# A change to a kernel

A Trainium2 kernel in raw Bass. Each change is traced through the code before it is run; then its result is given, and at the end why.

## The inputs

From the reference program:

~~~python
D_MODEL = 1024
BATCH = 1
SEQ = 512
DEPTH = 2
DEC_BATCH = 8
DEC_SEQ = 4
PAST_LEN = 1024
PAGE_SIZE = 128
N_MIXERS = 2
N_SSM_LAYERS = (DEPTH + 1) // 2
N_ATTN_LAYERS = DEPTH // 2
SSM_GROUP = 16
SSM_GROUPS = D_MODEL // SSM_GROUP
SSM_STATE = 64
SWA_GROUPS = ((128, 1), (512, 4), (2048, 16))
N_SWA_GROUPS = len(SWA_GROUPS)
SWA_HEADS = 8
SWA_HEAD_DIM = 64
SWA_WIDTH = SWA_HEADS * SWA_HEAD_DIM
Q_BLOCK = 128
N_MEM = 256
MEM_HEADS = 4
MEM_HEAD_DIM = D_MODEL // MEM_HEADS
D_FF = -(-8 * D_MODEL // (3 * 256)) * 256
RMS_EPS = 1e-6
LOG_STEP_MIN = math.log(1e-3)
LOG_STEP_MAX = math.log(1e-1)
kernel_name = 'hybrid_s5_dilated_swa_memxattn_step'
~~~

The reference program's inputs, by name, type and shape:

~~~text
x_prompt: float32 [1, 512, 1024]
x_sample: float32 [8, 4, 1024]
mem_prompt: float32 [1, 256, 1024]
state_ssm_re: float32 [1, 8, 64, 64]
state_ssm_im: float32 [1, 8, 64, 64]
cache_swa0_k: float32 [1, 8, 128, 8, 64]
cache_swa0_v: float32 [1, 8, 128, 8, 64]
cache_swa1_k: float32 [1, 8, 512, 8, 64]
cache_swa1_v: float32 [1, 8, 512, 8, 64]
cache_swa2_k: float32 [1, 8, 1024, 8, 64]
cache_swa2_v: float32 [1, 8, 1024, 8, 64]
cache_mem_k: float32 [2, 8, 256, 4, 256]
cache_mem_v: float32 [2, 8, 256, 4, 256]
norm_mix_g: float32 [2, 1024]
norm_mem_g: float32 [2, 1024]
norm_memin_g: float32 [2, 1024]
norm_ffn_g: float32 [2, 1024]
ssm_lambda_re: float32 [1, 64, 64]
ssm_lambda_im: float32 [1, 64, 64]
ssm_b_re: float32 [1, 64, 64, 16]
ssm_b_im: float32 [1, 64, 64, 16]
ssm_c_re: float32 [1, 64, 16, 64]
ssm_c_im: float32 [1, 64, 16, 64]
ssm_d: float32 [1, 1024]
ssm_log_step: float32 [1, 64]
ssm_w_glu: float32 [1, 1024, 1024]
ssm_b_glu: float32 [1, 1024]
attn_w_qkv: float32 [1, 1024, 4608]
attn_q_norm_g: float32 [1, 3, 64]
attn_k_norm_g: float32 [1, 3, 64]
attn_w_o: float32 [1, 512, 1024]
mem_w_q: float32 [2, 1024, 1024]
mem_w_kv: float32 [2, 1024, 2048]
mem_q_norm_g: float32 [2, 256]
mem_k_norm_g: float32 [2, 256]
mem_w_o: float32 [2, 1024, 1024]
ffn_w_in: float32 [2, 1024, 5632]
ffn_w_out: float32 [2, 2816, 1024]
~~~

## The kernel

This version passes the check below. Parts that the changes do not touch are left out, as marked.

~~~python
from contextlib import ExitStack
import numpy as np
import concourse.bass as bass
from concourse import mybir
F32 = mybir.dt.float32
F32R = mybir.dt.float32r
I32 = mybir.dt.int32
ALU = mybir.AluOpType
ACT = mybir.ActivationFunctionType
AX = mybir.AxisListType.X
P = 128
D = 1024
KT = D // P
SEQ, DB, DS = 512, 8, 4
NS = DB * DS
T = SEQ + NS
HT = T // 2
# ... lines 18 to 23 left out
NB, BG = 4, 8
FF = 2816
FT = FF // P
SH, SD, SW = 8, 64, 512
NG = 3
RUNIT = 256
EPS = 1e-6
BIG = -1e30
UW = 11 * RUNIT
def hybrid_step(nc, a, o):
    with ExitStack() as ctx:
        names = {}
        def S(name):
            if name not in names:
                names[name] = ctx.enter_context(nc.semaphore(name))
            return names[name]
        class Lane:
            def __init__(self, eng, own):
                self.e, self.own, self.n, self.last = eng, own, {}, None
            def did(self, ins, sem=None):
                sem = sem or self.own
                ins.then_inc(S(sem), 1)
                self.n[sem] = self.n.get(sem, 0) + 1
                self.last = (sem, self.n[sem])
            def settle(self):
                if self.last:
                    self.e.wait_ge(S(self.last[0]), self.last[1])
            def need(self, sem, value):
                self.e.wait_ge(S(sem), value)
# ... lines 53 to 56 left out
        def rounded(name, buf, n, first=0):
            return nc.alloc_sbuf_tensor_at(name, [P, n], F32R, offset=at[buf] + 4 * first)
        ps = ctx.enter_context(nc.psum_tensor("ps", [P, 8, 512], F32))
# ... lines 60 to 64 left out
        hT = sb("hT", KT * T)[:].rearrange("p (k t) -> p k t", k=KT)
        ring = sb("ring", 2 * UW)
# ... lines 67 to 71 left out
        AR = 26944
        arena = sb("arena", AR)
# ... lines 74 to 81 left out
        items, units = {}, {}
# ... lines 83 to 109 left out
        def fill(pe, key):
            n = items[key]
            if n >= 8:
                pe.wait_ge(S(f"bank_free{n % 8}"), n // 8)
            return ps[:, n % 8, :]
        def filled(key, ins):
            ins.then_inc(S(f"bank_full{items[key] % 8}"), 1)
        def full(L, key):
            n = items[key]
            L.e.wait_ge(S(f"bank_full{n % 8}"), n // 8 + 1)
            return ps[:, n % 8, :]
# ... lines 121 to 124 left out
        def landed(e, key):
            n = items[key]
            e.wait_ge(S(f"bank_free{n % 8}"), n // 8 + 1)
        def uslot(key, kt):
            n = units[key]
            return ring[:, (n % 2) * UW:(n % 2) * UW + kt * RUNIT].rearrange("p (k c) -> p k c", k=kt)
        def uready(pe, key):
            n = units[key]
            pe.wait_ge(S(f"w_full{n % 2}"), wcount(n))
# ... lines 134 to 432 left out
        def sp_x8(sp, pas, k):
# ... lines 434 to 436 left out
            if n > NB:
                sp.wait_ge(S("x8_used"), n - NB)
# ... lines 439 to 472 left out
        def vec(L):
# ... lines 474 to 496 left out
            def cmul(or_, oi, ar, ai, br, bi, t1, t2):
                tt(t1, ar, br, ALU.mult)
                tt(t2, ai, bi, ALU.mult, dep=False)
                tt(or_, t1, t2, ALU.subtract)
# ... lines 501 to 596 left out
        def v_bbar(L):
# ... lines 598 to 610 left out
            L.tt(fi, fi, t2, ALU.subtract)
# ... lines 612 to 620 left out
        def v_decay(L):
# ... lines 622 to 624 left out
            def square():
# ... lines 626 to 628 left out
                L.tt(cs, t1, t2, ALU.subtract)
# ... lines 630 to 632 left out
        def v_rotations(L, j0, j1):
            cs, sn, t1, t2, t3 = [prm[:, i] for i in (6, 5, 7, 8, 9)]
            def square():
# ... lines 636 to 638 left out
                L.tt(cs, t1, t2, ALU.subtract)
# ... lines 640 to 652 left out
        def pool_qb(L, k):
            gs = slice(BG * k, BG * k + BG)
# ... lines 655 to 661 left out
            for q in range(2):
                g4 = slice(4 * q, 4 * q + 4)
                G4 = slice(BG * k + 4 * q, BG * k + 4 * q + 4)
# ... lines 665 to 672 left out
                L.did(g.tensor_tensor(QBr[:, g4], QBr[:, g4], t, ALU.subtract))
# ... lines 674 to 679 left out
        def v_ca(L, k):
            gs = slice(BG * k, BG * k + BG)
# ... lines 682 to 687 left out
            for t0, t1 in ((0, 5), (5, 9)):
# ... lines 689 to 694 left out
                L.tt(o0, o0, w, ALU.subtract)
# ... lines 696 to 698 left out
                L.did(nc.vector.scalar_tensor_tensor(out=o1.rearrange("p g t c -> p g (t c)"),
                                                     in0=o1.rearrange("p g t c -> p g (t c)"), scalar=-1.0,
                                                     in1=w.rearrange("p g t c -> p g (t c)"),
                                                     op0=ALU.mult, op1=ALU.subtract),
# ... lines 703 to 711 left out
        def a_norm8(L, k):
# ... lines 713 to 715 left out
            else:
                full(L, ("U", k - 1, 3))
            x8_ready(L.e, 1, k)
            for s in range(CH):
                L.did(nc.scalar.activation(ub[0:NCC, :, s, :], x8[0:NCC, s, :].rearrange("p (g c) -> p g c", g=16),
                                           ACT.Copy, scale=r8[0:NCC, s:s + 1]), "x8_used" if s == CH - 1 else None)
        def v_turned(L, k):
            if k == 1:
                L.need("mk_out", 16 * 4)
            for i in range(4):
                b = full(L, ("U", k, i))
                g0 = 16 * k + 4 * i
                free(L, ("U", k, i), nc.vector.tensor_tensor(
# ... lines 729 to 734 left out
        def v_states(L, k):
            gs = slice(BG * k, BG * k + BG)
# ... lines 737 to 759 left out
            for q in range(2):
                wr, wi = W[2 * q], W[2 * q + 1]
                g4 = slice(4 * q, 4 * q + 4)
                G4 = slice(BG * k + 4 * q, BG * k + 4 * q + 4)
# ... lines 764 to 770 left out
            L.tt(fi_, fi_, w2_, ALU.subtract)
# ... lines 772 to 781 left out
            L.tt(Sr[:, :, 1:], fr_, fi_, ALU.subtract)
# ... lines 783 to 787 left out
        def a_q(L, k):
            s = nc.scalar
            for i in (1, 3):
                b = full(L, ("Q", k, i))
                free(L, ("Q", k, i), s.activation(
                    Qt[:, i // 2, 4 * (i % 2):4 * (i % 2) + 4].rearrange("p g n -> p (g n)"), b[:, :], ACT.Copy))
        def a_taps(L, k):
            s = nc.scalar
            for i in range(4):
# ... lines 797 to 799 left out
                L.did(s.activation(Kp[i // 2][:, i % 2::2, 8 * GC:],
                                   b[0:GC, :].rearrange("p (g n) -> p g n", g=4)[:, :, GC:], ACT.Copy), "taps_copied")
# ... lines 802 to 809 left out
        def a_yT(L, k):
            s = nc.scalar
            for f in range(2):
                for q in range(2):
                    b = full(L, ("yT", k, f, q))
                    v4 = b[:, 0:4 * NCC].rearrange("p (s n) -> p s n", s=4)
                    ft = 2 * k + f
                    ins = s.activation(hT[:, ft, 0:SEQ].rearrange("p (c s) -> p s c", s=CH)[:, 4 * q:4 * q + 4],
                                       v4[:, :, 0:NC], ACT.Copy)
                    if q == 0:
                        free(L, ("yT", k, f, q), ins)
                    else:
                        L.did(ins)
                        free(L, ("yT", k, f, q), s.activation(
                            hT[:, ft, SEQ:].rearrange("p (b s) -> p s b", s=DS), v4[:, :, NC:], ACT.Copy))
        def a_stats_mem(L):
# ... lines 826 to 832 left out
            L.did(s.activation(scr[0:1, 0:1], epst[0:1], ACT.Copy), "mss_ready")
            L.need("mss_ms", 1)
            L.did(s.activation(mss[:, 8:10], mss[:, 8:10], ACT.Sqrt), "mss_sqrt")
        def a_stats8(L, k):
# ... lines 837 to 842 left out
            if k == NB - 1:
                L.settle()
                L.did(s.activation(scr[0:1, 0:1], epst[0:1], ACT.Copy), "ss8_ready")
# ... lines 846 to 894 left out
        def a_xT(L):
            for f in range(KT):
                b = full(L, ("xT", f))
                free(L, ("xT", f), nc.scalar.activation(xT[:, f, 0:SEQ], b[:, :], ACT.Copy))
            for q in range(2):
                b = full(L, ("xsT", q))
                free(L, ("xsT", q), nc.scalar.activation(xT[:, 4 * q:4 * q + 4, SEQ:],
                                                         b[:, 0:4 * NS].rearrange("p (f n) -> p f n", f=4), ACT.Copy))
        def pe_uq(pe, k):
            t = nc.tensor
            pe.wait_ge(S("x8_used"), k + 1)
            for i in range(4):
                b = fill(pe, ("U", k, i))
# ... lines 908 to 910 left out
                filled(("U", k, i), ins)
# ... lines 912 to 918 left out
        def pe_w(pe, k):
            t = nc.tensor
            for i in range(4):
                landed(pe, ("Q", k, i))
                landed(pe, ("U", k, i))
# ... lines 924 to 932 left out
        def pe_k(pe, k):
# ... lines 934 to 937 left out
            for i2 in range(2):
                b = [fill(pe, ("K", k, 2 * i2 + r)) for r in range(2)]
                for g in range(4):
                    gp = 4 * i2 + g
                    for j, ca in enumerate((CAr, CAi)):
                        for r in range(2):
                            q = slice(64 * r, 64 * r + 64)
# ... lines 945 to 948 left out
        def pe_y(pe, k, i2):
# ... lines 950 to 957 left out
            q = [slice(64 * r, 64 * r + 64) for r in range(2)]
# ... lines 959 to 979 left out
        def pe_yT(pe, k):
# ... lines 981 to 983 left out
            for f in range(2):
                for q in range(2):
                    b = fill(pe, ("yT", k, f, q))
                    for s in range(4):
                        ins = t.transpose(b[:, NCC * s:NCC * s + NCC],
                                          yb[0:NCC, 4 * q + s, P * f:P * f + P], ident[0:NCC, 0:NCC])
                    filled(("yT", k, f, q), ins)
        def v_final(L):
            m, w, w2 = [x.rearrange("p (g b) -> p g b", g=GP) for x in (tA[:, 0:256], tA[:, 256:512], tA[:, 512:768])]
            a4 = [apw[:, i, 4].unsqueeze(2).to_broadcast([P, GP, DB]) for i in range(2)]
            L.cmul(m, w2, h0[:, 0], h0[:, 1], a4[0], a4[1], w, tB[:, 0:256].rearrange("p (g b) -> p g b", g=GP))
            L.tt(ws[:, 0], ws[:, 0], m, ALU.add)
# ... lines 996 to 1001 stand in the diff
            free(L, ("fin", 1), nc.vector.tensor_copy(tA[:, 2 * P:6 * P], b[:, :]))
        def pe_final(pe):
            t = nc.tensor
            pe.wait_ge(S("fin_ready"), 1)
            b = fill(pe, ("fin", 0))
            for i in range(2):
                ins = t.transpose(b[0:GP, P * i:P * i + P], fst[:, i], ident[:])
            filled(("fin", 0), ins)
            b = fill(pe, ("fin", 1))
# ... lines 1011 to 1026 left out
        memT1 = arena[:, 4352:4352 + KT * NM].rearrange("p (f m) -> p f m", f=KT)
# ... lines 1028 to 1042 left out
        def pe_memkv(pe, l):
# ... lines 1044 to 1053 left out
            for j in range(8):
                b = fill(pe, ("kv", l, j))
                uready(pe, ("kv", l, j))
                w = uslot(("kv", l, j), KT)
# ... lines 1058 to 1068 left out
        def a_memkv(L, l):
# ... lines 1070 to 1072 left out
            for f2 in range(KT // 2):
                b = full(L, ("memT", l, f2))
                L.did(s.activation(mT(l)[:, 2 * f2], b[:, 0:256], ACT.Copy, scale=g_memin(l, 2 * f2)))
                free(L, ("memT", l, f2), s.activation(mT(l)[:, 2 * f2 + 1], b[:, 256:512], ACT.Copy,
                                                      scale=g_memin(l, 2 * f2 + 1)))
            for j in range(8):
                if l == 1 and j == 4:
                    a_tiles(L, "glu", 0, lambda m: g_mem(0, m))
                elif l == 0 and j == 5:
                    a_root8(L)
                b = full(L, ("kv", l, j))
                if j < 4:
                    if 4 * l + j > 0:
                        L.need("mk_ready", 4 * l + j)
                    free(L, ("kv", l, j), s.activation(kraw.rearrange("p c n -> p (c n)"), b[:, :], ACT.Copy))
# ... lines 1088 to 1095 left out
                else:
                    jj = j - 4
                    free(L, ("kv", l, j), s.activation(
                        mV[:, l, :, 256 * jj:256 * jj + 256], b[:, :].rearrange("p (c n) -> p c n", c=2), ACT.Copy))
        def v_memkv(L, l, between=()):
# ... lines 1101 to 1118 left out
        def load_resid(sp, w, name, nu, kt):
            for j in range(4):
                for s in range(nu):
                    load_unit(sp, w, (name, j, s), kt, slice(P * kt * s, P * kt * (s + 1)), cols(j))
        def pe_resid(pe, name, kt, src):
            for j in range(4):
                uready(pe, (name, j, 0))
                w = uslot((name, j, 0), kt)
                for m in range(2):
                    keys = [(name, 2 * j + m, h) for h in range(2)]
                    b = [fill(pe, key) for key in keys]
                    for k in range(kt):
                        last = [nc.tensor.matmul(b[h][:, 0:HT], w[:, k, P * m:P * m + P], src[:, k, half(h)],
                                                 start=(k == 0), stop=(k == kt - 1)) for h in range(2)]
                    for key, ins in zip(keys, last):
                        filled(key, ins)
        def v_resid(L, name, k, after=None, gain=None, late=0):
            for m in range(KT):
                for h in range(2):
                    b = full(L, (name, m, h))
                    free(L, (name, m, h), nc.vector.tensor_tensor(xT[:, m, half(h)], xT[:, m, half(h)], b[:, 0:HT],
# ... lines 1140 to 1152 left out
        def v_low(L, k, m, n, gain):
            L.need("h_hi", KT * (0, 1, None, 2, 3)[k] + n + 1)
            L.did(nc.vector.scalar_tensor_tensor(out=hlo[:, m], in0=xT[:, m], scalar=gain(m),
                                                 in1=h_home(k)[:, m].bitcast(F32), op0=ALU.mult, op1=ALU.subtract), "h_lo")
# ... lines 1157 to 1162 left out
        def a_square(L, name, k, m):
            if name == "glu":
# ... lines 1165 to 1171 left out
        def a_high(L, k, m, gain):
            L.did(nc.scalar.activation(h_home(k)[:, m], xT[:, m], ACT.Copy, scale=gain(m)), "h_hi")
        def a_tiles(L, name, k, gain, before=None, late=0):
            for m in range(KT):
# ... lines 1176 to 1178 left out
                if name == "glu" and m == 0:
                    full(L, ("glu", KT - 1, 1))
# ... lines 1181 to 1186 left out
        def pe_norm(pe, k):
            t = nc.tensor
            pe.wait_ge(S("ss_used"), (KT - 1) * (k + 1))
            for h in range(2):
                b = fill(pe, ("ssq", k, h))
                filled(("ssq", k, h), t.matmul(b[:, 0:HT], ones[:], rstd[:, half(h)], start=True, stop=True))
        def a_norm(L, k):
            for h in range(2):
                b = full(L, ("ssq", k, h))
                free(L, ("ssq", k, h), nc.scalar.activation(rstd[:, half(h)], b[:, 0:HT], ACT.Sqrt, bias=epst[:],
                                                            scale=1.0 / D))
        def v_norm(L, k):
            landed(L.e, ("ssq", k, 0))
            landed(L.e, ("ssq", k, 1))
            L.did(nc.vector.reciprocal(rstd[:], rstd[:]))
            L.settle()
        def v_floor(L, k):
            for h in range(2):
                b = full(L, ("ssq", k, h))
# ... lines 1206 to 1213 stand in the diff
                    if n >= 2:
                        L.need("x_glu", n - 1)
# ... lines 1216 to 1221 stand in the diff
                    L.tt(xT[:, m, half(h)], xT[:, m, half(h)], sgb[:, h, 0:HT], ALU.add, sem="x_glu")
        ACT0 = KT * T
        act = arena[:, ACT0:ACT0 + FT * T].rearrange("p (k t) -> p k t", k=FT)
        mK_r, mV_r = rounded("mKT_r", "mKT", 2 * KT * NM), rounded("mV_r", "mV", 2 * 2 * D)
        hhi = rounded("h_hi_r", "hT", KT * T)[:].rearrange("p (k t) -> p k t", k=KT)
        hlo = rounded("h_lo_r", "arena", KT * T)[:].rearrange("p (k t) -> p k t", k=KT)
        alo = rounded("act_lo_r", "arena", FT * T, ACT0)[:].rearrange("p (k t) -> p k t", k=FT)
        WS0 = ACT0 + FT * T
        WP = KT * RUNIT
        wsp = [rounded("w_parts0_r", "arena", 2 * WP, WS0)[:].rearrange("p (i n) -> p i n", i=2),
               rounded("w_parts1_r", "hT", 2 * WP)[:].rearrange("p (i n) -> p i n", i=2)]
        HF0 = WS0 + 2 * WP
        hff = rounded("h_ffn_r", "arena", KT * T, HF0)[:].rearrange("p (k t) -> p k t", k=KT)
        sqf = arena[:, HF0 + KT * T:HF0 + KT * T + 2 * T].rearrange("p (i t) -> p i t", i=2)
        sgf = sqf
        sq2 = arena[:, HF0 + KT * T + 2 * T:HF0 + KT * T + 4 * T].rearrange("p (i t) -> p i t", i=2)
        sqt = arena[:, 14976:14976 + 2 * T].rearrange("p (i t) -> p i t", i=2)
        rq = sqt[:, 0]
        MR = KT * NM // T
        def ahi(l, k):
            if k < 2 * MR:
                base = (mK_r, mV_r)[k // MR]
                o_ = KT * NM * l + T * (k % MR)
                return base[:, o_:o_ + T]
            return hlo[:, k - 2 * MR] if k < 2 * MR + KT else hff[:, k - 2 * MR - KT]
        def sp_ffn(sp, l):
            wv = a["ffn_w_in"][l].rearrange("(k p) (h n) -> p k h n", p=P, h=2)
            def put(u, n, i=None):
                lo = u * P if i is None else (2 * i + u) * P
                src = wv[:, :, :, lo:lo + P] if i is None else wv[:, :, :, bass.ts(2 * i + u, P)]
                for h in range(2):
                    sp.dma_start(ring[:, (n % 2) * UW:(n % 2) * UW + KT * RUNIT].rearrange(
                        "p (k h c) -> p k h c", k=KT, h=2)[:, :, h], src[:, :, h]).then_inc(S(f"w_full{n % 2}"), 8 * 2)
            for u in range(2):
                n = units[("fi", l, u)]
                sp.wait_ge(S(unit_end[n - 2][0]), unit_end[n - 2][1])
                put(u, n)
            with sp.Fori(1, FT // 2) as i:
                for u in range(2):
                    n = units[("fi", l, u)]
# ... lines 1262 to 1265 left out
        def w_raw(l, key):
            if len(key) == 1:
                return uslot(("fi", l, key[0]), KT)
            return uslot((f"fo{l}", key[0], key[1]), FT // 2)[:, :, P * key[2]:P * key[2] + P]
        def w_part(q, i, key):
            kt, c = (KT, RUNIT) if len(key) == 1 else (FT // 2, P)
            return wsp[q % 2][:, i, 0:kt * c].rearrange("p (k c) -> p k c", k=kt)
        def piece_used(e, l, key, i=0):
            if len(key) == 1:
                m = items[("fi", l, key[0], 3)]
            elif key[1] == 1:
# ... lines 1277 to 1282 left out
        def a_split(L, l, key, i=0, reuse=True):
            q = piece(l, key)
            if len(key) == 1:
                n = units[("fi", l, key[0])]
# ... lines 1287 to 1290 left out
            else:
                uready(L.e, (f"fo{l}", key[0], key[1]))
                j = out_pieces.index(key)
                piece_used(L.e, l, out_pieces[j - 2] if j >= 2 else (FT - 2 + j,))
            nc.scalar.activation(w_part(q, 0, key), w_raw(l, key), ACT.Copy).then_inc(S(f"w_hi{q % 2}"), 1)
        def v_split(L, l, key, i=0):
            q = piece(l, key)
            L.e.wait_ge(S(f"w_hi{q % 2}"), i + (q // 2 + 1))
            nc.vector.tensor_tensor(w_part(q, 1, key), w_raw(l, key), w_part(q, 0, key).bitcast(F32), ALU.subtract) \
              .then_inc(S(f"w_split{q % 2}"), 1)
        def mm3_halves(outs, w, k, cs, xhi, xlo, start, stop):
            t = nc.tensor
            for n, (wp, x) in enumerate(((w[0], xhi), (w[0], xlo), (w[1], xhi))):
                last = [t.matmul(outs[h], wp[:, k, cs], x[:, half(h)], start=start and n == 0, stop=stop and n == 2)
                        for h in range(2)]
            return last
        def pe_ffn(pe, l):
            def unit_step(u, i):
# ... lines 1309 to 1312 left out
                for j in range(2):
# ... lines 1314 to 1316 left out
                    for k in range(KT):
                        if first and j == 0:
                            pe.wait_ge(S("h_lo"), KT * (2 * l + 1) + k + 1)
                        last = mm3_halves([ps[:, m % 8, 0:HT] for m in pair], w, k, slice(P * j, P * j + P),
                                          hff[:, k], hlo[:, k], k == 0, k == KT - 1)
                    for m, ins in zip(pair, last):
# ... lines 1323 to 1330 left out
            for j, s, mm in out_pieces:
# ... lines 1332 to 1334 left out
                keys = [(f"fo{l}", 2 * j + mm, h) for h in range(2)]
                b = [fill(pe, key) if s == 0 else ps[:, items[key] % 8, :] for key in keys]
                for k in range(FT // 2):
# ... lines 1338 to 1340 left out
                    last = mm3_halves([x[:, 0:HT] for x in b], w, k, slice(0, P), ahi(l, tile), alo[:, tile],
                                      s == 0 and k == 0, s == 1 and k == FT // 2 - 1)
                if s == 1:
                    for key, ins in zip(keys, last):
                        filled(key, ins)
                else:
                    last[1].then_inc(S("half_used"), 1)
        def a_ffn(L, l):
            last = FT // 2 - 1
            def unit_step(u, i, final=False):
                if u == 0:
                    a_split(L, l, (1,), i)
                elif final:
# ... lines 1354 to 1356 left out
                if final:
                    for k in range(MR * u, MR * u + MR):
                        L.need("act_made", 2 * FT * l + 2 * k + 2)
                        L.did(nc.scalar.activation(ahi(l, k), act[:, k], ACT.Copy), "a_hi")
# ... lines 1361 to 1364 left out
            with L.e.Fori(0, last) as i:
                for u in range(2):
                    unit_step(u, i)
            for u in range(2):
                unit_step(u, last, True)
            for k in range(2 * MR, FT):
                if k == 2 * MR:
                    L.need("act_made", 2 * FT * (l + 1))
                L.did(nc.scalar.activation(ahi(l, k), act[:, k], ACT.Copy), "a_hi")
# ... lines 1374 to 1384 left out
        def v_ffn(L, l):
            last = FT // 2 - 1
            def v_act_low(k):
                L.need("a_hi", FT * l + k + 1)
                L.did(nc.vector.tensor_tensor(alo[:, k], act[:, k], ahi(l, k).bitcast(F32), ALU.subtract), "a_lo")
            def unit_step(u, i, final=False):
                if u == 0:
                    v_split(L, l, (1,), i)
                elif final:
# ... lines 1394 to 1400 left out
                for j in range(4):
                    m, h = items[("fi", l, u, j)], half(j % 2)
                    L.e.wait_ge(S(f"bank_full{m % 8}"), i + (m // 8 + 1))
                    nc.vector.tensor_tensor(sgf[:, u, h] if j < 2 else act[:, k, h], ps[:, m % 8, 0:HT], rstd[:, h],
# ... lines 1405 to 1411 left out
            with L.e.Fori(0, last) as i:
                for u in range(2):
                    unit_step(u, i)
            for u in range(2):
                unit_step(u, last, True)
# ... lines 1417 to 1420 left out
            for n, (j, s, m) in enumerate(out_pieces):
# ... lines 1422 to 1425 left out
                if s == 1:
                    for h in range(2):
# ... lines 1428 to 1430 left out
                        free(L, key, nc.vector.tensor_tensor(x, x, b[:, 0:HT], ALU.add))
# ... lines 1432 to 1434 left out
        def wcount(n):
            if not wsum:
                tot = [0, 0]
                for key, q in units.items():
# ... lines 1439 to 1441 left out
        M = Space(arena, AR, 0)
        pm = M.take(2 * 4 * NM, "p (i t n) -> p i t n", i=2, t=4)
        pmT = M.take(2 * 2 * SEQ, "p (i c t) -> p i c t", i=2, c=2)
        M.at = KT * T
        qT = M.take(KT * T, "p (f t) -> p f t", f=KT)
        QZ0 = M.at
        sqb = M.take(2 * 2 * T, "p (i d t) -> p i d t", i=2, d=2)
# ... lines 1449 to 1458 left out
        xhi = rounded("x_hi_r", "arena", KT * T, KT * T)[:].rearrange("p (k t) -> p k t", k=KT)
        wq_parts = [rounded(f"wq{i}_r", "arena", 2 * WP, x)[:].rearrange("p (i k n) -> p i k n", i=2, k=KT)
                    for i, x in enumerate((KS0, CK0 + 4 * D))]
        wo_hi = [rounded(f"wo{i}_hi_r", "arena", WP, x)[:].rearrange("p (k n) -> p k n", k=KT)
                 for i, x in enumerate((KS0, QZ0))]
        wo_lo = [rounded(f"wo{i}_lo_r", "arena", WP, x)[:].rearrange("p (k n) -> p k n", k=KT)
# ... lines 1465 to 1467 left out
        def mw_raw(l, n):
            return uslot(("mq", l, n) if n < MH else (f"mo{l}", n - MH, 0), KT)
# ... lines 1470 to 1472 left out
        def a_wsplit(L, l, n):
            q = 2 * MH * l + n
            uready(L.e, ("mq", l, n) if n < MH else (f"mo{l}", n - MH, 0))
            if n % MH >= 2:
                mw_used(L.e, l, n - 2)
            elif n >= MH:
                full(L, ("ssT", l, DB - 1))
            nc.scalar.activation(mw_part(n, 0), mw_raw(l, n), ACT.Copy).then_inc(S(f"mw_hi{q % 2}"), 1)
        def v_wsplit(L, l, n):
            q = 2 * MH * l + n
            L.e.wait_ge(S(f"mw_hi{q % 2}"), q // 2 + 1)
            nc.vector.tensor_tensor(mw_part(n, 1), mw_raw(l, n), mw_part(n, 0).bitcast(F32), ALU.subtract) \
# ... lines 1485 to 1490 left out
        qz = arena[:, QZ0:QZ0 + KT * DB * NS].rearrange("p (f n) -> p f n", f=KT)
# ... lines 1492 to 1496 left out
        def tsl(t):
            return slice(P * t, P * t + P) if t < 4 else slice(SEQ, T)
        def ck_ready(e, l, n):
            e.wait_ge(S(f"ck{n % 4}"), 16 * (4 * l + n // 4 + 1))
        def sp_cache(sp, l):
            for n in range(2 * DB):
# ... lines 1503 to 1509 left out
                elif n == 0 and l == 0:
                    for i in range(4):
                        landed(sp, ("yT", NB - 1, i // 2, i % 2))
                    landed(sp, ("fin", 1))
                elif n == 0:
                    landed(sp, ("wo", KT - 1, 1))
                elif n == 2:
# ... lines 1517 to 1519 left out
        def pe_memattn(pe, l):
            t = nc.tensor
            def lengths(h):
                pe.wait_ge(S("qss_ready"), MH * l + h + 1)
                for i in range(2):
                    b = fill(pe, ("mn", l, h, i))
                    filled(("mn", l, h, i), t.matmul(b[:, 0:HT], ones[:], sqb[:, h % 2, 0, half(i)], start=True, stop=True))
            for h in range(MH):
                w = pe_wready(pe, l, h)
                for d in range(2):
                    if d and h >= 1:
                        lengths(h - 1)
                    elif d:
                        pe_norm(pe, 3 * l)
                    keys = [("mq", l, h, 2 * d + i) for i in range(2)]
                    b = [fill(pe, key)[:, 0:HT] for key in keys]
                    for n in range(KT):
# ... lines 1537 to 1539 left out
                        last = mm3_halves(b, w, k, slice(P * d, P * d + P), hhi[:, k], hlo[:, k], n == 0, n == KT - 1)
                    for key, ins in zip(keys, last):
# ... lines 1542 to 1628 left out
            for j in range(4):
                w = pe_wready(pe, l, MH + j)
                for m in range(2):
                    keys = [(f"mo{l}", 2 * j + m, h) for h in range(2)]
                    b = [fill(pe, key)[:, 0:HT] for key in keys]
                    for k in range(KT):
                        last = mm3_halves(b, w, k, slice(P * m, P * m + P), xhi[:, k], hhi[:, k], k == 0, k == KT - 1)
                    for key, ins in zip(keys, last):
                        filled(key, ins)
        def a_memattn(L, l):
# ... lines 1639 to 1644 left out
            for h in range(MH):
                for i in range(4):
# ... lines 1647 to 1652 left out
                    L.did(s.activation(sqb[:, h % 2, d, hf], b[:, 0:HT], ACT.Square), "q_sq")
                    free(L, ("mq", l, h, i), s.activation(qT[:, 2 * h + d, hf], b[:, 0:HT], ACT.Copy, scale=g_mq(l, d)))
# ... lines 1655 to 1657 left out
            def turned_weights(g):
                b = full(L, ("mp", l, g, 1))
                free(L, ("mp", l, g, 1), s.activation(pmT[:, g % 2, 1], b[:, :], ACT.Copy))
            def finish(g):
                for d in range(2):
                    b = full(L, ("mo", l, g, d))
                    L.did(s.activation(xhi[:, 2 * g + d, 0:SEQ], b[:, :], ACT.Copy), "x_hi")
# ... lines 1665 to 1674 left out
            def sample_keys(bb):
                if bb >= 2:
                    landed(L.e, ("ssT", l, bb - 2))
                for i in (1, 3):
                    b = full(L, ("skT", l, bb, i))
                    free(L, ("skT", l, bb, i), s.activation(KTs[:, bb % 2, 2 * i:2 * i + 2].rearrange("p f m -> p (f m)"),
                                                            b[:, :], ACT.Copy))
# ... lines 1682 to 1697 left out
            free(L, ("so", l), s.activation(oS, b[:, 0:MD], ACT.Copy))
            b = full(L, ("soT", l))
            L.did(s.activation(xhi[:, :, SEQ:].rearrange("p (h d) n -> p d h n", d=2),
                               b[:, 0:256].rearrange("p (d h n) -> p d h n", d=2, h=MH), ACT.Copy), "x_hi")
        def v_memattn(L, l):
# ... lines 1703 to 1705 left out
            def scaled(h):
                L.settle()
                for i in range(2):
                    b = full(L, ("mn", l, h, i))
                    free(L, ("mn", l, h, i), v.scalar_tensor_tensor(out=rq[:, half(i)], in0=b[:, 0:HT], scalar=1.0 / MD,
# ... lines 1711 to 1732 left out
            def finish(g):
                for d in range(2):
                    L.need("x_hi", 9 * l + 2 * g + d + 1)
                    b = full(L, ("mo", l, g, d))
                    free(L, ("mo", l, g, d), v.tensor_tensor(hhi[:, 2 * g + d, 0:SEQ], b[:, :],
                                                             xhi[:, 2 * g + d, 0:SEQ].bitcast(F32), ALU.subtract))
# ... lines 1739 to 1925 left out
        def a_ssplit(L, u):
# ... lines 1927 to 1929 left out
            nc.scalar.activation(s_part(u, 0), s_raw(u), ACT.Copy).then_inc(S("s_hi"), 1)
# ... lines 1931 to 1941 left out
        def pe_qkv(pe):
# ... lines 1943 to 1964 left out
            for n in range(24):
# ... lines 1966 to 1968 left out
                keys = [("qk", n, h) for h in range(2)]
                b = [fill(pe, key)[:, 0:HT] for key in keys]
                for k in range(KT):
                    if n == 0:
                        pe.wait_ge(S("s_lo"), k + 1)
                    last = mm3_halves(b, w, k, slice(P * d, P * d + P), hhi[:, k], slo[:, k], k == 0, k == KT - 1)
# ... lines 1975 to 1988 left out
            for u in range(12, 18):
# ... lines 1990 to 2003 left out
                for c in range(2):
                    for k in range(KT):
                        for m, (x, y) in enumerate(passes):
                            last = [t.matmul(b[i][:, 256 * c:256 * c + 256], x[:, k, tsl(2 * i + c)], y[:, k, :],
# ... lines 2008 to 2084 left out
        def v_qkv(L):
            v = nc.vector
            def floor(n):
                L.settle()
                for h in range(2):
                    b = full(L, ("ql", n, h))
                    free(L, ("ql", n, h), v.scalar_tensor_tensor(out=rqq[:, n % 2, half(h)], in0=b[:, 0:HT], scalar=1.0 / SD,
# ... lines 2092 to 2111 left out
        def v_first_h(L):
            for m in range(KT):
                L.need("s_hi_made", m + 1)
                L.did(nc.vector.scalar_tensor_tensor(
                    out=residues(slo[:, m, 0:SEQ]), in0=by_residue(xT[:, m, 0:SEQ]), scalar=g_mix(1, m),
                    in1=residues(hhi[:, m, 0:SEQ].bitcast(F32)), op0=ALU.mult, op1=ALU.subtract))
                L.did(nc.vector.scalar_tensor_tensor(
                    out=slo[:, m, SEQ:], in0=xT[:, m, SEQ:], scalar=g_mix(1, m), in1=hhi[:, m, SEQ:].bitcast(F32),
                    op0=ALU.mult, op1=ALU.subtract), "s_lo")
            v_sum_squares(L, 2, KT - 2)
            v_sum_squares(L, 2, KT - 1)
        def a_first_h(L):
            full(L, ("fo0", KT - 1, 1))
            for m in range(KT):
# ... lines 2126 to 2128 left out
                L.did(nc.scalar.activation(residues(hhi[:, m, 0:SEQ]), by_residue(xT[:, m, 0:SEQ]), ACT.Copy,
                                           scale=g_mix(1, m)))
                L.did(nc.scalar.activation(hhi[:, m, SEQ:], xT[:, m, SEQ:], ACT.Copy, scale=g_mix(1, m)), "s_hi_made")
# ... lines 2132 to 2134 left out
        def pe_attn(pe):
# ... lines 2136 to 2149 left out
            rows_ = [slice(64 * e, 64 * e + 64) for e in range(2)]
            for n in range(NA + 2):
# ... lines 2152 to 2175 left out
                if n >= 2:
# ... lines 2177 to 2180 left out
                    for c in range(6):
                        for e, q in enumerate(rows_):
                            hc = slice(SD * (2 * f + e), SD * (2 * f + e) + SD)
# ... lines 2184 to 2187 left out
        def v_own_samples(L):
# ... lines 2189 to 2193 left out
            for g in range(NG):
                for h in range(2):
                    q = slice(64 * h, 64 * h + 64)
# ... lines 2197 to 2208 left out
        def v_attn(L):
            v = nc.vector
            for n in range(NA + 2):
# ... lines 2212 to 2221 left out
                if n < NA:
# ... lines 2223 to 2226 left out
                    elif n == 0:
# ... lines 2228 to 2240 left out
                if n >= 2:
                    b = full(L, ("ao", m))
                    free(L, ("ao", m), v.tensor_copy(hT[:, m // 4, slice(m % 4, SEQ, 4)], b[:, 0:P]))
        def a_attn(L):
            s = nc.scalar
            for n in range(NA + 2):
                m = n - 2
                if 1 <= n <= NA:
# ... lines 2249 to 2251 left out
                    L.did(s.activation(sc2[:, i], sc2[:, i], ACT.Copy, scale=sa[:, x + 11:x + 12]), "ap_second")
                if n >= 2:
                    for i in range(2):
                        b = full(L, ("ap", m, i))
                        free(L, ("ap", m, i), s.activation(pT2[:, 512 * i:512 * i + 512], b[:, :], ACT.Copy))
# ... lines 2257 to 2273 left out
        def sp_swacache(sp):
            for n in range(2 * DB):
# ... lines 2276 to 2281 left out
                elif n == 3:
                    landed(sp, ("ao", NA - 1))
                    sp.wait_ge(S("v_stored"), 32 * 6)
                elif n >= 12:
# ... lines 2286 to 2290 left out
                elif n >= 4:
# ... lines 2292 to 2307 left out
        def pe_sattn(pe):
# ... lines 2309 to 2347 left out
            for s in range(2):
# ... lines 2349 to 2371 left out
                for two in range(2):
# ... lines 2373 to 2381 left out
                    elif s == 0:
# ... lines 2383 to 2394 left out
        def v_sattn(L):
# ... lines 2396 to 2421 left out
            for nb in range(DB):
# ... lines 2423 to 2429 left out
                elif nb == 5:
# ... lines 2431 to 2447 left out
            for s in range(2):
                b = full(L, ("oT", s))
                for h in range(2):
                    q = slice(64 * h, 64 * h + 64)
                    x = b[q, 4 * h:4 * h + 1]
                    i_ = bass.AP(x.tensor, x.offset, [x.ap[0], [P + 8, 4], [NS, 4], [1, DS]])
                    ins = v.tensor_copy(hT[q, 0:4, SEQ + 16 * s:SEQ + 16 * s + 16].rearrange("p f (b t) -> p f b t", b=4), i_)
# ... lines 2455 to 2458 left out
        def a_sattn(L):
# ... lines 2460 to 2468 left out
            for nb in range(DB):
                if nb >= 2:
                    scores_done(L.e, nb - 2)
                for i in (1, 3, 5, 6):
                    b = full(L, ("bkT", nb, i))
                    free(L, ("bkT", nb, i), s_.activation(KTx[nb % 2][:, i].rearrange("p f j -> p (f j)"), b[:, :],
                                                          ACT.Copy))
# ... lines 2476 to 2478 left out
            for s in range(2):
                b = full(L, ("bp", s, 1))
                for c in range(3):
                    ins = s_.activation(by_batch(pTx[:, s, 4 + c]), by_row(b[:, P * c:P * c + P]), ACT.Copy)
# ... lines 2483 to 2486 left out
                free(L, ("bo", s), s_.activation(oSx[s], b[:, :], ACT.Copy))
        yo = arena[:, 17000:17000 + 2 * D].rearrange("p (i n) -> p i n", i=2)
# ... lines 2489 to 2498 left out
        def a_out(L):
            for tt in range(5):
# ... lines 2501 to 2503 left out
                free(L, ("out", tt, 0), nc.scalar.activation(yo[0:rows(tt), tt % 2, 0:512], b[0:rows(tt), :], ACT.Copy))
# ... lines 2505 to 2517 left out
        def a_ahead(L, l):
            def step(m):
                if m in (2, 4):
                    a_wsplit(L, l, MH + 1 + m // 2)
                elif m == 6:
                    a_split(L, l, (0,), reuse=False)
            return step
        def v_ahead(L, l):
            def step(m):
                if m in (1, 3):
                    v_wsplit(L, l, MH + 2 + m // 2)
                elif m == 5:
# ... lines 2530 to 2532 left out
        def _(sp):
            sp_params(sp)
            sp_x8(sp, 0, 0)
            load_unit(sp, a["mem_w_kv"][0], ("kv", 0, 0), KT, slice(0, D), cols(0))
            load_unit(sp, a["mem_w_kv"][0], ("kv", 0, 1), KT, slice(0, D), cols(1))
            for j in range(2, 8):
                if j < NB + 1:
                    sp_x8(sp, 0, j - 1)
                elif j == NB + 1:
                    sp_x8(sp, 1, 0)
                load_unit(sp, a["mem_w_kv"][0], ("kv", 0, j), KT, slice(0, D), cols(j))
# ... lines 2544 to 2547 left out
            load_unit(sp, a["ssm_w_glu"][0], ("glu", 0, 0), KT, slice(0, D), cols(0))
            for k in range(NB):
                if k + 1 < NB:
                    sp_x8(sp, 1, k + 1)
                sp_toeplitz(sp, k)
            for i in range(2):
                landed(sp, ("yT", NB - 1, 1, i))
            load_unit(sp, a["ssm_w_glu"][0], ("glu", 1, 0), KT, slice(0, D), cols(1))
            sp_final(sp)
            for j in (2, 3):
                load_unit(sp, a["ssm_w_glu"][0], ("glu", j, 0), KT, slice(0, D), cols(j))
            for j in range(8):
                load_unit(sp, a["mem_w_kv"][1], ("kv", 1, j), KT, slice(0, D), cols(j))
# ... lines 2561 to 2564 left out
            for l in range(2):
# ... lines 2566 to 2568 left out
                for h in range(MH):
                    load_unit(sp, a["mem_w_q"][l], ("mq", l, h), KT, slice(0, D), cols(h))
# ... lines 2571 to 2578 left out
        def _(pool):
            L = Lane(pool, "pool_done")
            pool_consts(L)
            for k in range(NB):
# ... lines 2583 to 2597 left out
        def _(sc):
# ... lines 2599 to 2604 left out
            a_norm8(L, 0)
            a_q(L, 0)
            a_taps(L, 0)
            a_norm8(L, 1)
            for k in range(NB):
                if k + 1 < NB:
                    a_q(L, k + 1)
                a_gelu(L, k)
                if k + 1 < NB:
                    a_taps(L, k + 1)
# ... lines 2615 to 2620 stand in the diff
            a_memattn(L, 0)
            a_tiles(L, "mo0", 1, lambda m: g_ffn(0, m), a_ahead(L, 0))
            a_norm(L, 1)
            a_ffn(L, 0)
            a_first_h(L)
            a_qkv(L)
            a_attn(L)
            a_sattn(L)
            a_tiles(L, "wo", 3, lambda m: g_mem(1, m), late=4)
            a_wsplit(L, 1, 0)
# ... lines 2631 to 2636 left out
        def _(vv):
# ... lines 2638 to 2641 left out
            v_params_turned(L)
            v_params(L)
            v_states_turned(L)
            v_powers(L)
            v_bbar(L)
            v_memkv(L, 0, (v_decay, lambda L: v_rotations(L, 0, 4), lambda L: v_rotations(L, 4, 5)))
            v_stats8(L)
            v_root8(L)
            v_rotations(L, 5, 6)
            for k in range(NB):
# ... lines 2652 to 2657 stand in the diff
            for m in range(KT):
                v_sum_squares(L, 0, m)
                v_low(L, 0, m, m, lambda m: g_mem(0, m))
            v_wsplit(L, 0, 0)
            v_memattn(L, 0)
            v_resid(L, "mo0", 1, v_ahead(L, 0), lambda m: g_ffn(0, m))
            v_norm(L, 1)
            v_ffn(L, 0)
            v_first_h(L)
            v_masks(L)
# ... lines 2668 to 2679 left out
        def _(pe):
# ... lines 2681 to 2684 left out
            pe_w(pe, 0)
            pe_k(pe, 0)
            for k in range(NB):
                if k + 1 < NB:
                    pe_uq(pe, k + 1)
                pe_y(pe, k, 0)
                if k + 1 < NB:
                    pe_w(pe, k + 1)
                pe_y(pe, k, 1)
                if k + 1 < NB:
# ... lines 2695 to 2704 stand in the diff
            pe_qkv(pe)
            pe_attn(pe)
            pe_sattn(pe)
            pe_resid(pe, "wo", 4, hT)
            pe_memattn(pe, 1)
            pe_ffn(pe, 1)
            pe_out(pe)
_SWA_OUT = [(1, 1, 128, 8, 64)] * 2 + [(1, 1, 512, 8, 64)] * 4
_OUTS = ([(1, 512, 1024), (8, 4, 1024), (1, 1, 64, 64), (1, 1, 64, 64)] + _SWA_OUT
         + [(2, 1, 256, 4, 256)] * 2 + [(1, 8, 64, 64)] * 2 + [(1, 8, 4, 8, 64)] * 6)
def kernel(**inputs):
# ... lines 2716 to 2725 left out
    outs = [nc.dram_tensor(f"out_{i}_dram", shape, _mybir.dt.float32, kind="ExternalOutput").ap()
# ... lines 2727 to 2730 left out
~~~

## The check

Each version is built for the chip and then run in the instruction-level simulator with its race detector on. The run must end, and the outputs must be finite and agree with the reference within bounds. A version can fail by a data race, a semaphore race, a deadlock, NaN or inf, wrong values, a read of memory that it has not written, or a refusal by the build. The simulator fills memory that was never written with NaN and refuses most reads of bytes that still belong to an earlier tile.

## Change 1, to the kernel above

~~~diff
--- before.py
+++ after.py
@@ -996,6 +996,7 @@
             L.tt(ws[:, 1], ws[:, 1], w2, ALU.add)
             L.cp(tB[:, 0:256].rearrange("p (b g) -> p g b", b=DB), ws[:, 0])
             L.cp(tB[:, 256:512].rearrange("p (b g) -> p g b", b=DB), ws[:, 1], sem="fin_ready")
+            v_ylow(L)
             b = full(L, ("fin", 0))
             free(L, ("fin", 0), nc.vector.tensor_copy(tA[0:GP, 0:2 * P], b[0:GP, 0:2 * P]))
             b = full(L, ("fin", 1))
@@ -1206,8 +1207,50 @@
                 free(L, ("ssq", k, h), nc.vector.tensor_scalar(rstd[:, half(h)], b[:, 0:HT], EPS / D, EPS * EPS,
                                                                ALU.mult, ALU.add))
         sgb = arena[:, 24592:24592 + 2 * T].rearrange("p (i t) -> p i t", i=2)
+        yhi = rounded("y_hi_r", "arena", KT * T, 6400)[:].rearrange("p (k t) -> p k t", k=KT)
+        ylo = rounded("y_lo_r", "arena", KT * T, 6400 + KT * T)[:].rearrange("p (k t) -> p k t", k=KT)
+        glu_hi = [rounded(f"glu{i}_hi_r", "arena", KT * RUNIT, i * KT * RUNIT)[:].rearrange("p (k c) -> p k c", k=KT)
+                  for i in range(2)]
+        glu_ring = rounded("glu_lo_r", "ring", 2 * UW)
+        def glu_lo(j):
+            n = units[("glu", j, 0)] % 2
+            return glu_ring[:, n * UW:n * UW + KT * RUNIT].rearrange("p (k c) -> p k c", k=KT)
+        def a_gsplit(L, j):
+            uready(L.e, ("glu", j, 0))
+            if j == 1:
+                full(L, ("U", NB - 1, 3))
+            elif j >= 2:
+                full(L, ("glu", 2 * j - 3, 1))
+            L.did(nc.scalar.activation(glu_hi[j % 2], uslot(("glu", j, 0), KT), ACT.Copy), "g_hi")
+        def v_gsplit(L, j):
+            L.need("g_hi", j + 1)
+            L.did(nc.vector.tensor_tensor(glu_lo(j), uslot(("glu", j, 0), KT), glu_hi[j % 2].bitcast(F32), ALU.subtract),
+                  "g_split")
+        def a_yhigh(L):
+            landed(L.e, ("yT", NB - 1, 1, 1))
+            for m in range(KT):
+                L.did(nc.scalar.activation(yhi[:, m], hT[:, m], ACT.Copy), "y_hi")
+        def v_ylow(L):
+            for m in range(KT):
+                L.need("y_hi", m + 1)
+                L.did(nc.vector.tensor_tensor(ylo[:, m], hT[:, m], yhi[:, m].bitcast(F32), ALU.subtract), "y_lo")
+        def pe_glu(pe):
+            for j in range(4):
+                pe.wait_ge(S("g_split"), j + 1)
+                w = [glu_hi[j % 2], glu_lo(j)]
+                for m in range(2):
+                    keys = [("glu", 2 * j + m, h) for h in range(2)]
+                    b = [fill(pe, key)[:, 0:HT] for key in keys]
+                    for k in range(KT):
+                        if (j, m) == (0, 0):
+                            pe.wait_ge(S("y_lo"), k + 1)
+                        last = mm3_halves(b, w, k, slice(P * m, P * m + P), yhi[:, k], ylo[:, k], k == 0, k == KT - 1)
+                    for key, ins in zip(keys, last):
+                        filled(key, ins)
         def a_glu(L):
             for m in range(KT):
+                if m % 2 == 0 and m < 6:
+                    a_gsplit(L, m // 2 + 1)
                 for h in range(2):
                     b = full(L, ("glu", m, h))
                     n = 2 * m + h
@@ -1216,6 +1259,8 @@
                     free(L, ("glu", m, h), nc.scalar.activation(sgb[:, h, 0:HT], b[:, 0:HT], ACT.Sigmoid, bias=b_glu(m)))
         def v_glu(L):
             for m in range(KT):
+                if m % 2 == 0 and m < 6:
+                    v_gsplit(L, m // 2 + 1)
                 for h in range(2):
                     landed(L.e, ("glu", m, h))
                     L.tt(sgb[:, h, 0:HT], sgb[:, h, 0:HT], hT[:, m, half(h)], ALU.mult, dep=False)
@@ -2615,6 +2660,9 @@
                 a_yT(L, k)
                 if k + 2 < NB:
                     a_norm8(L, k + 2)
+                elif k + 2 == NB:
+                    a_gsplit(L, 0)
+            a_yhigh(L)
             a_glu(L)
             a_memkv(L, 1)
             a_wsplit(L, 0, 0)
@@ -2652,6 +2700,7 @@
                 v_turned(L, k)
                 v_ca(L, k)
                 v_states(L, k)
+            v_gsplit(L, 0)
             v_final(L)
             v_glu(L)
             v_memkv(L, 1)
@@ -2695,10 +2744,7 @@
                     pe_k(pe, k + 1)
                 pe_yT(pe, k)
             pe_final(pe)
-            for f in range(2):
-                for i in range(2):
-                    landed(pe, ("yT", NB - 1, f, i))
-            pe_resid(pe, "glu", KT, hT)
+            pe_glu(pe)
             pe_memkv(pe, 1)
             pe_memattn(pe, 0)
             pe_ffn(pe, 0)
~~~

### Trace

1. The diff, hunk by hunk.
 - `v_final`: `v_ylow(L)` goes in after the `fin_ready` copy and before the `fin` banks are read. It reads hT and yhi and writes ylo.
 - Definitions: yhi, ylo and `glu_hi[0..1]` in the arena, and `glu_ring` over ring; functions `glu_lo`, `a_gsplit`, `v_gsplit`, `a_yhigh`, `v_ylow`, `pe_glu`; semaphores g_hi, g_split, y_hi, y_lo.
 - `a_glu` and `v_glu`: splits 1..3 at m = 0, 2, 4.
 - Scalar main: `a_gsplit(L, 0)` at k = 2, and `a_yhigh` after the loop.
 - Vector main: `v_gsplit(L, 0)` before `v_final`.
 - Tensor main: four `landed` waits and `pe_resid("glu")` leave; `pe_glu` enters.

2. Arena addresses in 4-byte columns. KT*T = 8*544 = 4352 and KT*RUNIT = 2048. `glu_hi[0]` is 0..2048 and `glu_hi[1]` is 2048..4096. memT1 is 4352..6400. yhi is 6400..10752 and ylo is 10752..15104. sgb is 24592..25680 and AR is 26944, so nothing exceeds the arena. memT1 ends exactly where yhi starts. `sqt` starts at 14976, so it shares 128 columns with ylo[7]; hlo (0..4352) shares both glu_hi slots.

3. Can hlo or sqt be written while the glu matmuls still read? In `a_tiles`, `if name == "glu" and m == 0: full(L, ("glu", KT - 1, 1))` makes the Scalar engine wait for the last glu group. `v_low` needs `h_hi`, which that path produces. `a_tiles(L, "glu", ...)` is called in `a_memkv(L, 1)` at j == 4, after `a_glu`. Matmuls complete in program order, as the Trainium skill's TensorE page states, so the last bank_full covers every glu read. hhi also overwrites hT only past this point, after gating has used the F32 y. The hlo overlap closes there; sqt is first written in `a_square`, ahead of that wait, but after `a_glu` has waited for every glu bank.

4. Is the weight low part sound in place? With kv 0 as units 0..7, the four glu units fall in slots 0, 1, 0, 1. `glu_lo(j)` takes `n * UW` to `+ KT * RUNIT`, exactly the raw unit. Scalar reads raw after `uready` and bumps g_hi; Vector waits for j+1, then subtracts with output address equal to input address, element for element. PE waits `g_split` j+1. The bytes are F32R written by the Vector instruction under the new name, and the high part is written rounded by Scalar. The next load of a slot waits on `unit_end[n-2]`; its table is left out, but pe_glu fills the same keys in the same order, so the last one, ("glu", 2j+1, 1), still follows the last read. Input and output are both in SBUF and of equal footprint, so no operand rule is met.

5. Do the glu_hi slots turn over safely? j=0 writes slot 0. j=1 writes slot 1 after `full(("U", 3, 3))`. j=2 rewrites slot 0 after `full(("glu", 1, 1))`, the last group of j=0. j=3 waits ("glu", 3, 1), the last of j=1. The index 2j-3 gives 1 and 3, which is correct.

6. What held columns 0..4096 earlier? The layout is left out; x8 and ub each need 8*256 = 2048 columns. For j=0 the write follows `a_yT(L, 2)` on the Scalar queue. PE order in trip k=2 is `pe_uq(3)`, pe_y, `pe_w(3)`, pe_y, `pe_k(3)`, `pe_yT(2)`, so the yT(2) banks being full means the U transposes of k=3 have finished. The last x8 read, `a_norm8(3)`, ran in trip k=1. Either buffer is dead at 0, and at 2048 for j=1. If another buffer sits there, the printed lines do not show it.

7. Removed waits: four `landed` of ("yT", 3, f, i). They ordered PE reads of hT behind Scalar's copies. Now PE reads yhi and ylo. `a_yhigh` waits the last yT bank_free, incremented by the last hT copy, with earlier copies ahead of it on Scalar; the skill describes that queue as strict FIFO. `v_ylow` waits `y_hi` m+1, and PE waits `y_lo` k+1 in the first pair (j, m) = (0, 0) for k = 0..7. Later pairs follow all eight. yhi is covered through y_lo, since each y_lo increment comes after its y_hi. Both T columns 0..512 and 512..544 of hT are written in `a_yT` (the q == 1 branch writes the samples). The replacement chain is complete.

8. Deadlock test by queues. Vector: v_gsplit(0), v_final up to fin_ready, v_ylow, fin copies, v_glu. Scalar: a_gsplit(0) in trip 2, a_yT(3), a_yhigh, a_glu. PE: pe_yT(3), pe_final, pe_glu. v_ylow needs y_hi, which needs only yT(3), ahead of pe_final; pe_final needs fin_ready, ahead of v_ylow. SP: glu 0 before the loop; glu 1 after yT(3) landed; sp_final needs fin, which Vector frees without glu; glu 2 needs bank ("glu", 1, 1).

9. First, middle and last glu trips. m=0: Scalar splits unit 1 without needing any glu bank; Vector follows, g_split = 2. PE j=0 needs g_split 1, y_lo 8. m=2: both engines have emptied m=0,1, unit 2 loads after ("glu", 1, 1), split 2 gives g_split = 3 while PE runs j=1. m=4: split 3 after ("glu", 3, 1), g_split = 4 for j=3. No cycle forms. Each new semaphore has one incrementing engine, counting upward, never cleared, so no wait can be met by a different increment.

10. Banks: pe_glu slices 0:HT = 272 fp32, 1088 bytes, within one 2 KiB bank. `mm3_halves` starts only at k=0, n=0 and stops at k=7, n=2; the two halves use separate consecutive items, hence separate banks.

11. Does the arena at 6400..15104 hold live data when yhi and ylo are written? Most k-loop operands are dead: yT(3) follows every pe_y. tA, tB, ws, fst, h0 and apw are the concern: `a_yhigh` may run beside v_final, and PE may read fst and tB during `v_ylow`. Their addresses are left out, so this cannot be tested. `v_ylow` sits after the last ws read, which fits a layout where ylo covers finished work. Later DMA into the arena by `sp_cache` at l=0 stands after the kv 1 loads if its call is in the l loop; kv(1, 7) waits kv(1, 5) on PE, past pe_glu.

12. Arithmetic: hi·hi + hi·lo + lo·hi replaces a single matmul pass, so values should move nearer the reference. The riskiest access is the arena write of yhi and ylo beside v_final; the printed waits close all other readers, and no printed line shows an overlap there. The forecast is a pass, with a data race on an unprinted address as the residual danger.

Verdict before the run: it passes the check (chance of passing: 72 in 100).

### Result

The version passed the check. It also gave the right result on a Trainium2 chip.

## Why change 1 passed

A near version failed with a data race:

~~~text
RaceCondition: Single-core race (core 0)
READ(hT) without proper synchronization with prior op WRITE(hT) which is Activation instruction #178, but this READ is only synchronized with Activation instructions through #177.
Prior Instruction I-1269 : ACT Activation wait:S[bank_full3]>=16 out=[dt.float32@hT_set+3264:[[4352, 128], [1, 4], [8, 64]]] in=[dt.float32@ps_set+1536:[[4096, 128], [72, 4], [1, 64]], 0, 1, 0] func=ActivationFunctionType.Copy  update:S[bank_free3]++1
Current Instruction I-1284 : ACT Activation out=[dt.float32r@y_hi_r_49_set+3264:[[4352, 128], [1, 544]]] in=[dt.float32@hT_set+3264:[[4352, 128], [1, 544]], 0, 1, 0] func=ActivationFunctionType.Copy  update:S[y_hi]++1
~~~

From that version to this one:

~~~diff
--- before.py
+++ after.py
@@ -1228,4 +1228,5 @@
                   "g_split")
         def a_yhigh(L):
+            landed(L.e, ("yT", NB - 1, 1, 1))
             for m in range(KT):
                 L.did(nc.scalar.activation(yhi[:, m], hT[:, m], ACT.Copy), "y_hi")
~~~

The place that could most easily have broken is the Scalar engine reading back its own output. `a_yT` writes hT with Activation copies. `a_yhigh` then reads hT with Activation on the same engine. Issue order alone does not order that read after the write.

The near version shows it. Its message names I-1269 writing `hT_set+3264` and I-1284 reading from the same offset into `y_hi_r_49`. 3264 = 6 × 544, so the tile is hT[:, 6], written in `a_yT(L, 3)` with f = 0, q = 0. The read was synchronized "only ... through #177", one short of the writer #178.

The versions differ by one line: `landed(L.e, ("yT", NB - 1, 1, 1))`. It makes Scalar wait for the bank_free that the last hT copy raises, and every earlier copy precedes that copy on the engine. `v_ylow` reads hT only after `y_hi`, so it inherits the wait.

The deciding rule, that same-engine program order is not enough, comes from the message. The Trainium skill's Vector engine page agrees in kind: a same-engine read-after-write was measured stale without a semaphore, a ScalarE accumulator case included. The near version on a chip: not run.

The trace in hindsight. The forecast was right. Step 7 decided it: "`a_yhigh` waits the last yT bank_free, incremented by the last hT copy". It treats that wait as cover for the PE reads and does not single out Scalar's own read of hT, the pair in the near version's message. One inference in step 12 does not hold on the printed code: "values should move nearer the reference". The removed `pe_resid` pass multiplied hT itself, which the message shows as float32, while the new passes use parts rounded to F32R and leave out lo·lo. No printed line shows a gain in accuracy, and the run shows only that the values stayed within the bounds. 

Steps 4, 6, 8 and 11 rest on left-out lines: the unit table and `unit_end`, x8 and ub placement, and the addresses of tA, tB, ws and fst. The passing run settles in the simulator that no yhi or ylo write met an unordered access beside `v_final`. The right result on the chip came without those addresses being printed.

To carry over. When a change makes an engine read a buffer that the same engine wrote, look for a wait or an explicit drain that covers the last write before the first read; on the Scalar engine, queue order alone was reported as a race here.
